# Hybrid attention layer with two gated feed-forward blocks and normalised output

A Trainium2 kernel in Tile, and a series of changes to it. Each change is traced through the code, then its result is given.

The kernel keeps activations transposed, 128 features on the partitions by 512 tokens, and runs a gated feed-forward block, two kinds of attention, a second feed-forward block and a gated output stage. The operands of the large f32 products are split into a high and a low part, and `mm3` adds three tensor-engine products into one PSUM bank; `Weights` streams and splits the weight blocks in a fixed order. In `ffn_seven` the first `PLAIN` blocks are dense while the `todo` list builds form tiles from `h`; the remaining blocks use seven half-size products over those form tiles. During attention `Fill` interleaves projection work with the score, softmax and value steps. Tiles are placed in tagged slots, and the framework's dependency tracking orders the engines and the reuse of each slot.

## The inputs

The reference program's inputs, by name, type and shape:

~~~text
x: float32 [1, 512, 1024]
p: float32 [1, 1, 512, 256]
ffn1_norm: float32 [1, 1024]
ffn1_w1: float32 [1, 1024, 2816]
ffn1_w3: float32 [1, 1024, 2816]
ffn1_w2: float32 [1, 2816, 1024]
mix_norm: float32 [1, 1024]
w_in: float32 [1, 1024, 4888]
cmp_pos_k: float32 [1, 32, 64]
cmp_w1_k: float32 [1, 2048, 128]
cmp_w2_k: float32 [1, 128, 64]
cmp_pos_v: float32 [1, 32, 64]
cmp_w1_v: float32 [1, 2048, 128]
cmp_w2_v: float32 [1, 128, 64]
w_up_nsa: float32 [1, 512, 1024]
w_up_moba: float32 [1, 512, 1024]
w_out: float32 [1, 1024, 1024]
ffn2_norm: float32 [1, 1024]
ffn2_w1: float32 [1, 1024, 2816]
ffn2_w3: float32 [1, 1024, 2816]
ffn2_w2: float32 [1, 2816, 1024]
ple_norm: float32 [1, 1024]
w_ple_gate: float32 [1, 1024, 1024]
w_ple: float32 [1, 256, 1024]
final_norm: float32 [1024]
~~~

## The kernel

This version passes the check below. Parts that the changes do not touch are left out, as marked.

~~~python
from contextlib import ExitStack
import concourse.bass as bass
import concourse.tile as tile
from concourse import mybir
from concourse.masks import make_identity
from concourse._compat import with_exitstack
F32 = mybir.dt.float32
F32R = mybir.dt.float32r
AF = mybir.ActivationFunctionType
ALU = mybir.AluOpType
AX = mybir.AxisListType
P = 128
S = 512
D = 1024
KD = D // P
FF = 2816
NF = FF // P
BIG = 1e30
EPS = 1e-6
NC_BLK = 31
PLAIN = {"a": 6, "b": 5}
class Weights:
    def __init__(self, nc, pools, units, ahead, split):
        self.nc, (self.raw, self.hl) = nc, pools
        self.units, self.ahead, self.nsplit = units, ahead, split
        self.loaded, self.parts, self.at = {}, {}, 0
        self.n_load = self.n_split = 0
        self.out_pool = None
        self.hi_on_pool = set()
        self.pieces = 2
        self.limit = len(units)
    def _load(self):
        u = self.n_load
        ap = self.units[u][1]
        t = self.raw.tile([P, 1024], F32, tag="raw", name=f"raw{u}")
        w = ap.shape[-1]
        if u >= self.pieces:
            self.nc.sync.dma_start(t[:, :w], ap)
        self.loaded[u] = (t, w)
        self.n_load += 1
    def load_piece(self, u, a, b):
        while self.n_load <= u:
            self._load()
        self.nc.sync.dma_start(self.loaded[u][0][:, a:b], self.units[u][1][:, a:b])
    def _split(self):
        u = self.n_split
        while self.n_load <= u:
            self._load()
        t, w = self.loaded.pop(u)
        nc = self.nc
        if len(self.units[u]) > 2:
            hl = self.out_pool.tile([P, 2, 1024], F32R, tag=f"whl{u}", name=f"whl{u}")
        else:
            hl = self.hl.tile([P, 2, 1024], F32R, tag="whl", name=f"whl{u}")
        src, hi, lo = t[:, :w], hl[:, 0, :w], hl[:, 1, :w]
        key = self.units[u][0]
        if key[0] == "wgate":
            both = hl.rearrange("p z c -> p (z c)")[:, :2 * w].rearrange("p (k z c) -> p z k c", z=2, c=24)
            src, hi, lo = src.rearrange("p (k c) -> p k c", c=24), both[:, 0], both[:, 1]
        early = key[0] == "win" and key[1] < 7
        if key[0] in self.hi_on_pool and not early:
            nc.gpsimd.tensor_scalar(hi, src, 1.0, 0.0, op0=ALU.mult, op1=ALU.add)
        else:
            nc.scalar.activation(hi, src, AF.Copy)
        nc.vector.tensor_sub(lo, src, hi.bitcast(F32))
        self.parts[u] = hl
        self.n_split += 1
    def split_piece(self, u, a, b, hl):
        t = self.loaded[u][0]
        self.nc.gpsimd.tensor_scalar(hl[:, 0, a:b], t[:, a:b], 1.0, 0.0, op0=ALU.mult, op1=ALU.add)
        self.nc.vector.tensor_sub(hl[:, 1, a:b], t[:, a:b], hl[:, 0, a:b].bitcast(F32))
    def skip(self, n):
        for u in range(n):
            self.loaded.pop(u)
        self.n_split = self.at = n
        self._split()
    def get(self, key):
        u = self.at
        assert self.units[u][0] == key, (self.units[u][0], key)
        n = len(self.units)
        while self.n_split <= min(u + self.nsplit, n - 1, self.limit):
            if len(self.units[self.n_split]) > 2 and self.out_pool is None:
                break
            self._split()
        while self.n_load <= min(u + self.ahead, n - 1):
            self._load()
        self.at += 1
        return self.parts.pop(u)
    def take(self, key):
        u = self.at
        assert self.units[u][0] == key and self.n_split == u, (self.units[u][0], key)
        while self.n_load <= min(u + 2, len(self.units) - 1):
            self._load()
        self.at = self.n_split = u + 1
        return self.loaded.pop(u)[0]
@with_exitstack
def tile_hybrid_layer(ctx: ExitStack, tc: tile.TileContext, io, out):
    nc = tc.nc
    PSUM = bass.MemoryType.PSUM
    act, dve, pool, pe = nc.scalar, nc.vector, nc.gpsimd, nc.tensor
    def sbuf(stack, name, bufs=1):
        return stack.enter_context(tc.tile_pool(name=name, bufs=bufs, reuse_waits="tile"))
# ... lines 103 to 108 left out
    ps = ctx.enter_context(tc.tile_pool(name="ps", bufs=2, space=PSUM))
    def bank(tag, name):
        return ps.tile([P, 512], F32, tag=tag, name=name, bufs={"s": 3, "po": 1}.get(tag, 2))
# ... lines 112 to 122 left out
    GA, GB = 23, 31
# ... lines 124 to 126 left out
    W5 = [GA + x for x in range(n0 + n1, KD)]
    fill_order = W0 + W1 + list(range(14, 23)) + W5
    units += [win(t) for t in fill_order]
    for d2 in range(4):
# ... lines 131 to 133 left out
    for f in range(NF):
        units += [(("w1b", f), io["w1b"][f])]
        if f < PLAIN["b"]:
            units += [(("w3b", f), io["w3b"][f])]
    for d in range(KD):
# ... lines 139 to 141 left out
    W = Weights(nc, (wraw, whl), units, 4, 2)
    h = [None] * KD
    warm = hp.tile([P, P], F32, tag="h7", name="warm")
    dve.memset(warm, 0.0)
    dummy = cst.tile([P, 1], F32, name="dummy")
    act.activation(dummy, warm[:, 0:1], AF.Copy)
    wb = bank("po", "warm")
    for _ in range(2):
        pe.matmul(wb, lhsT=warm, rhs=warm.unsqueeze(1).to_broadcast([P, 4, P]), start=True, stop=True)
    gain = cst.tile([P, 4, KD], F32, name="gain")
    act.dma_start(gain, io["gains"])
    W.hi_on_pool = {"win"}
    for k in range(KD):
        h[k] = hp.tile([P, S], F32, tag=f"h{k}", name=f"h{k}")
# ... lines 156 to 159 left out
    ident = cst.tile([P, P], F32, name="ident")
    make_identity(nc, ident)
    ones = cst.tile([P, P], F32, name="ones")
    pool.memset(ones, 1.0)
    eps = cst.tile([P, 1], F32, name="eps")
    pool.memset(eps, EPS)
    uh, ul = [None] * KD, [None] * KD
    ssum, last_part = [None], [None]
    def scaled(d, n, squares=True):
        uh[d] = up.tile([P, S], F32R, tag=f"uh{d}", name=f"uh{n}_{d}")
        ul[d] = up.tile([P, S], F32R, tag=f"ul{d}", name=f"ul{n}_{d}")
        g = gain[:, n, d:d + 1]
        last_part[0] = act.activation(uh[d], h[d], AF.Identity, scale=g)
        dve.scalar_tensor_tensor(ul[d], h[d], g, uh[d].bitcast(F32), op0=ALU.mult, op1=ALU.subtract)
        if squares:
            add_squares(d, n)
    def add_squares(d, n):
        if d == 0:
            ssum[0] = nrm.tile([P, S], F32, tag="ssum", bufs=1, name=f"ssum{n}")
            act.activation(ssum[0], h[d], AF.Square)
        else:
            sq = nrm.tile([P, S], F32, tag="sq", name=f"sq{n}_{d}")
            act.activation(sq, h[d], AF.Square)
            dve.tensor_add(ssum[0], ssum[0], sq)
    def norm_rows(n):
        b = bank("t", f"nb{n}")
        pe.matmul(b, lhsT=ones, rhs=ssum[0], start=True, stop=True)
        r = nrm.tile([P, S], F32, tag="R", bufs=1, name=f"R{n}")
        act.activation(r, b, AF.Sqrt, bias=eps, scale=1.0 / D)
        dve.reciprocal(r, r)
        return r
    last_mm = [None]
    def mm3(out_ap, w, ah, al, first, last):
        pe.matmul(out_ap, lhsT=w[:, 0], rhs=ah, start=first, stop=False)
        pe.matmul(out_ap, lhsT=w[:, 0], rhs=al, start=False, stop=False)
        last_mm[0] = pe.matmul(out_ap, lhsT=w[:, 1], rhs=ah, start=False, stop=last)
    def split2(hi, lo, src):
        act.activation(hi, src, AF.Copy)
        dve.tensor_sub(lo, src, hi.bitcast(F32))
    def ffn_seven(sfx, n, PLAIN, again, first=None):
        st = ExitStack()
        gp = sbuf(st, "g" + sfx)
        fp = sbuf(st, "fm" + sfx)
        sp = sbuf(st, "cw" + sfx, 2)
        tp = sbuf(st, "ft" + sfx, 2)
        w1, w3 = io["w1" + sfx], io["w3" + sfx]
        ghl = [None] * NF
        gf = [None] * NF
        H = S // 2
        Q = D // 2
        def parts(t, src):
            act.activation(t[:, 0], src, AF.Copy)
            dve.tensor_sub(t[:, 1], src, t[:, 0].bitcast(F32))
        def gate(f, b1, b3):
            t1 = tp.tile([P, S], F32, tag="t1", name=f"t1{sfx}{f}")
            dve.tensor_mul(t1, b1, R)
            act.activation(t1, t1, AF.Silu)
            if f < PLAIN - 1:
                t3 = tp.tile([P, S], F32, tag="t3", name=f"t3{sfx}{f}")
            else:
                t3 = gf[f] = home(f)
            dve.tensor_mul(t3, b3, R)
            dve.tensor_mul(t3, t3, t1)
            if f < PLAIN - 1:
                ghl[f] = gp.tile([P, 2, S], F32R, tag=f"g{f}", name=f"g{sfx}{f}")
                parts(ghl[f], t3)
        def home(f):
            j = f - (PLAIN - 1)
            if j < 2 * KD:
                return up.tile([P, S], F32, tag=("uh", "ul")[j // KD] + str(j % KD), name=f"gf{sfx}{f}")
            return hp.tile([P, S], F32, tag=f"h{j - 2 * KD}", name=f"gf{sfx}{f}")
# ... lines 231 to 241 left out
        def form_tiles():
            t = fp.tile([P, 4, 2, H], F32R, tag="fa", name="f11")
            f11.extend(t[:, k] for k in range(4))
            for to, c in ((f13, "b"), (f2, "c"), (f42, "d")):
                for x in range(2):
                    t = fp.tile([P, 2, 2, S], F32R, tag=f"f{c}{x}", name=f"f{c}{x}")
                    to.extend(t[:, k] for k in range(2))
        def normal(d):
            dve.scalar_tensor_tensor(h[d], h[d], gain[:, n - 1, d:d + 1], R, op0=ALU.mult, op1=ALU.mult)
        def forms(k):
            if not f11:
                form_tiles()
            a, b = h[k], h[k + 4]
            parts(f11[k], a[:, lo_])
            parts(f2[k], b)
            dve.tensor_sub(a[:, lo_], a[:, lo_], a[:, hi_])
            dve.tensor_sub(a[:, hi_], a[:, hi_], b[:, hi_])
            dve.scalar_tensor_tensor(b[:, hi_], a[:, lo_], -1.0, b[:, hi_], op0=ALU.mult, op1=ALU.subtract)
            dve.tensor_add(b[:, lo_], b[:, lo_], b[:, hi_])
            parts(f13[k], a)
            parts(f42[k], b)
        raw1, raws, sums, s2h, A, B, L, x1, u2, c1, c2, ba, bb, bd = ({} for _ in range(14))
        def load_sums(f):
            if f >= NF:
                return
            t = sums[f] = sp.tile([P, 2, Q], F32, tag="s13", name=f"s13{f}")
            nc.sync.dma_start(t[:, 0], w1[f][:, 0:Q])
            nc.sync.dma_start(t[:, 1], w3[f][:, Q:D])
            pool.dma_start(t, w3[f][:, 0:Q].unsqueeze(1).to_broadcast([P, 2, Q]), accum_op=ALU.add)
        def load_last(f):
            if f >= NF:
                return
            t = raws[f] = sp.tile([P, 2, Q], F32, tag="lr", name=f"lr{f}")
            nc.sync.dma_start(t[:, 1], w3[f][:, Q:D])
        def prep_s2(f):
            t = hp.tile([P, Q], F32, tag=f"h{6 + f % 2}", name=f"s2{f}")
            dve.tensor_add(t, sums[f][:, 1], raw1[f][:, 0:Q])
            s2h[f] = sp.tile([P, 2, Q], F32R, tag="s2h", name=f"s2h{f}")
            act.activation(s2h[f][:, 0], t, AF.Copy)
            dve.tensor_add(raws[f][:, 0], t, raw1[f][:, Q:D])
            dve.tensor_sub(s2h[f][:, 1], t, s2h[f][:, 0].bitcast(F32))
        def high(to, f, src, name):
            t = to[f] = W.hl.tile([P, 2, 1024], F32R, tag="whl", name=f"{name}{f}")
            act.activation(t[:, 0], src, AF.Copy)
        def low(t, src):
            dve.tensor_sub(t[:, 1], src, t[:, 0].bitcast(F32))
        def flat(t):
            return t.rearrange("p a c -> p (a c)")
        def prod(b, w, c0, kind, first):
            fm = form[kind]
            for k in range(4):
                c = slice(c0 + k * P, c0 + (k + 1) * P)
                for wz, z in ((0, 0), (0, 1), (1, 0)):
                    pe.matmul(b, lhsT=w[:, wz, c], rhs=fm(k, z), start=(first and k == 0 and wz + z == 0),
                              stop=(k == 3 and wz == 1), skip_group_check=not first)
        def finish_t(f):
            t = hp.tile([P, H], F32, tag="h5", name=f"t{f}")
            dve.tensor_add(t, bb[f], x1[f])
            c2[f] = tp.tile([P, S], F32, tag="t3", name=f"c2{f}")
            dve.tensor_sub(c2[f][:, hi_], bd[f], t)
        def finish_c12(f):
            dve.tensor_add(c1[f][:, hi_], bb[f], x1[f])
            act.activation(c1[f][:, hi_], c1[f][:, hi_], AF.Silu)
        def finish_c21(f):
            dve.tensor_sub(c2[f][:, lo_], bd[f], u2[f])
            gf[f] = home(f)
            dve.tensor_mul(gf[f], c2[f], c1[f])
        late = iter(range(PLAIN - 1, NF))
        def convert(m, pool_, tag):
            for x in range(m):
                f = next(late, None)
                if f is None:
                    return
                if x == 0:
                    t = pool_.tile([P, m, 2, S], F32R, tag=tag, name=f"g{sfx}{tag}")
                ghl[f] = t[:, x]
                parts(ghl[f], gf[f])
        def up_first(b1, b3):
            ws = [fp.tile([P, 2, 1024], F32R, tag=t, name=f"whl{u}") for u, t in enumerate(("fa", "fb0"))]
            ssum[0] = nrm.tile([P, S], F32, tag="ssum", bufs=1, name="ssum0")
            sqs = []
            with tc.manual_schedule():
                for k in range(KD):
                    if k % 2 == 0:
                        W.split_piece(0, k * P, k * P + 256, ws[0])
                    scaled(k, first, False)
                    if k % 2 == 0:
                        W.split_piece(1, k * P, k * P + 256, ws[1])
                    c = slice(k * P, (k + 1) * P)
                    for b, w in zip((b1, b3), ws):
                        mm3(b, w[:, :, c], uh[k], ul[k], k == 0, k == KD - 1)
                    if k % 2 == 0:
                        sq2 = sp.tile([P, 2, S], F32, tag=("s13", "lr")[k // 4], name=f"sq0_{k}")
                    act.activation(sq2[:, k % 2], h[k], AF.Square)
                    sqs.append(sq2[:, k % 2])
                act.activation(dummy, eps, AF.Sqrt)
                W.skip(2)
                for k in range(1, KD):
                    dve.tensor_add(ssum[0], sqs[0] if k == 1 else ssum[0], sqs[k])
                    if k == 4:
                        W._split()
        W.limit = W.at + 2 * PLAIN - 1
        last = R = None
        todo = [lambda d=d: normal(d) for d in (0, 4, 1, 5, 2, 6, 3, 7)], *([lambda k=k: forms(k)] for k in range(4))
        todo = list(todo)
        for f in range(PLAIN):
            b1, b3 = bank("mm", f"p1{sfx}{f}"), bank("s", f"p3{sfx}{f}")
            if first is not None and f == 0:
                up_first(b1, b3)
            else:
                for b, key in ((b1, "w1"), (b3, "w3")):
                    w = W.get((key + sfx, f))
                    for k in range(KD):
                        c = slice(k * P, (k + 1) * P)
                        mm3(b, w[:, :, c], uh[k], ul[k], k == 0, k == KD - 1)
                    if R is None:
                        with tc.issue_after(last_mm[0].ins):
                            R = norm_rows(sfx)
            if last is not None:
                gate(*last)
            last = (f, b1, b3)
            if R is not None and todo:
                for x in todo.pop(0):
                    x()
            if f == PLAIN - 2:
                for x in range(2):
                    load_sums(PLAIN + x)
                    load_last(PLAIN + x)
        raw1[PLAIN] = W.take(("w1" + sfx, PLAIN))
        high(A, PLAIN, raw1[PLAIN], "wa")
        low(A[PLAIN], raw1[PLAIN])
        prep_s2(PLAIN)
        gate(*last)
        with tc.manual_schedule():
            for f in range(PLAIN, NF + 1):
                now, old, end = f < NF, f > PLAIN, f == NF - 1
                if now:
                    ba[f] = bank("mm", f"pa{sfx}{f}")[:, :H]
                    prod(ba[f], A[f], 0, "b11", True)
                if old and now:
                    finish_t(f - 1)
                    low(L[f - 1], flat(raws[f - 1]))
                    load_last(f + 1)
                if now:
# ... lines 386 to 388 left out
                    xu = hp.tile([P, 2, H], F32, tag=f"h{3 + f % 2}", name=f"xu{f}")
# ... lines 390 to 397 left out
                if now:
                    c1[f] = tp.tile([P, S], F32, tag="t1", name=f"c1{f}")
# ... lines 400 to 441 left out
            for d in range(KD):
                h[d] = hp.tile([P, S], F32, tag=f"h{d}", name=f"hq{d}")
# ... lines 444 to 455 left out
    hs = nc.dram_tensor("h_spill", (P, KD, S), F32).ap()
# ... lines 457 to 462 left out
    Rm = [None]
    def proj(key, name, tag="mm"):
        w = W.get(("win", key))
        b = bank(tag, name)
        for k in range(KD):
            c = slice(k * P, (k + 1) * P)
            mm3(b, w[:, :, c], uh[k], ul[k], k == 0, k == KD - 1)
            yield
        return b
# ... lines 472 to 478 left out
    def q_tile(t, name):
        b = yield from proj(t, name)
        qf = tmp.tile([P, S], F32, tag="f", name=name + "f")
        dve.scalar_tensor_tensor(qf, b, -0.125, Rm[0], op0=ALU.mult, op1=ALU.mult)
        q = qp.tile([P, 2, S], F32R, tag="q", name=name)
        for a in range(2):
            r, o = slice(64 * a, 64 * a + 64), slice(64 - 64 * a, 128 - 64 * a)
            act.activation(q[r, a], qf[r], AF.Copy)
            dve.tensor_sub(q[o, a], qf[r], q[r, a].bitcast(F32))
        return q
    def k_tile(t, name):
        b = yield from proj(t, name)
        kf = tmp.tile([P, S], F32, tag="f", name=name + "f")
        dve.tensor_mul(kf, b, Rm[0])
        kk = kp.tile([P, 2, 2, S], F32R, tag="k", name=name)
        for a in range(2):
            r, o = slice(64 * a, 64 * a + 64), slice(64 - 64 * a, 128 - 64 * a)
            act.activation(kk[r, a, 0], kf[r], AF.Copy)
            dve.tensor_sub(kk[r, a, 1], kf[r], kk[r, a, 0].bitcast(F32))
            pool.dma_start(kk[o, a], kk[r, a])
        return kk
    def v_tile(t, name):
        b = yield from proj(t, name)
        vf = tmp.tile([P, S], F32, tag="f", name=name + "f")
        dve.tensor_mul(vf, b, Rm[0])
        v = kp.tile([P, 4, 2, P], F32R, tag="v", name=name)
# ... lines 505 to 514 left out
    def ga_tile(d):
        b = yield from proj(GA + d, f"ga{d}")
        ga[d] = hp.tile([P, S], F32, tag=f"h{d}", name=f"ga{d}")
        dve.tensor_mul(ga[d], b, Rm[0])
    def drain(gen):
        while True:
            try:
                next(gen)
            except StopIteration as e:
                return e.value
    dist = mc.tile([P, S], F32, name="dist")
    pool.iota(dist, pattern=[[-1, S]], base=384, channel_multiplier=1, allow_small_or_imprecise_dtypes=True)
    pool.affine_select(out=dist, in_=dist, pattern=[[-1, S]], compare_op=ALU.is_ge, fill=BIG, base=384, channel_multiplier=1)
    distc = mc.tile([P, 4, 32], F32, name="distc")
    pool.iota(distc, pattern=[[P, 4], [-16, 32]], base=-31, channel_multiplier=1, allow_small_or_imprecise_dtypes=True)
    pool.affine_select(out=distc, in_=distc, pattern=[[P, 4], [-16, 32]], compare_op=ALU.is_ge, fill=BIG, base=-31, channel_multiplier=1)
    rmask = mc.tile([P, 4], F32, name="rmask")
    pool.memset(rmask, 1.0)
    pool.affine_select(out=rmask, in_=rmask, pattern=[[P, 4]], compare_op=ALU.is_ge, fill=0.0, base=-31, channel_multiplier=1)
    hmask = mc.tile([P, 4], F32, name="hmask")
    pool.memset(hmask, 1.0)
    for sign, base in ((1, 0), (-1, 31)):
        pool.affine_select(out=hmask, in_=hmask, pattern=[[-32 * sign, 4]], compare_op=ALU.is_ge, fill=0.0, base=base, channel_multiplier=sign)
    pos = mc.tile([P, 2, 32], F32, name="pos")
    pool.dma_start(pos, io["pos"])
    cw2 = mc.tile([P, 2, P], F32, name="cw2")
    pool.dma_start(cw2, io["cw2"])
    slope_n = [2.0 ** (-(m + 0.5)) for m in range(8)]
    slope_m = [2.0 ** (-(m + 1.0)) for m in range(8)]
    bias = [hp.tile([P, 4, 4, 32], F32, tag=f"h{6 + g}", name=f"bc{g}") for g in range(2)]
    def cmp_bias(g):
        for hg in range(4):
            pool.tensor_scalar(bias[g][:, :, hg], distc, slope_n[4 * g + hg], 1.0, op0=ALU.mult, op1=ALU.mult)
    def slope_tile(slope, name):
        t = sm.tile([P, S], F32, tag="sd", name=name, bufs=2)
        pool.tensor_scalar(t, dist, slope, 1.0, op0=ALU.mult, op1=ALU.mult)
        return t
    def cmp_in(kv, b):
        f = hp.tile([P, S], F32, tag=f"h{4 + kv}", name=f"cf{kv}")
# ... lines 554 to 556 left out
        xa = ptp.tile([P, 2, 8, 2, 32], F32, tag="pt", name=f"xa{kv}")
        dve.memset(xa[:, :, :, :, 31:32], 0.0)
        for a in range(2):
            for g in range(2):
                for t in range(2):
                    r, o = slice(64 * g, 64 * g + 64), slice(64 * t, 64 * t + 64)
                    pool.tensor_add(xa[o, a, :, g, 0:31], fv[r, t, :, a:a + 31],
                                    pv[r, a, t].unsqueeze(2).to_broadcast([64, 8, 31]))
        return xa
    def cmp_parts(kv, xa):
        x = kp.tile([P, 16, 2, 64], F32R, tag="k", name=f"x{kv}")
        xv = xa.rearrange("p a b g c -> p (a b) (g c)")
        act.activation(x[:, :, 0], xv, AF.Copy)
        dve.tensor_sub(x[:, :, 1], xv, x[:, :, 0].bitcast(F32))
        return x
    def cmp_hidden(kv, x):
# ... lines 573 to 580 left out
        e = cp.tile([64, 2, P], F32, tag="he", name=f"he{kv}", bufs=1)
# ... lines 582 to 586 left out
        tb = bank("t", f"hT{kv}")
        pe.transpose(tb[:, :64], e[:, 0], ident[:64, :64])
        hid = cp.tile([P, 64], F32, tag="hid", name=f"hid{kv}")
        act.activation(hid, tb[:, :64], AF.Copy)
        return hid
    gts = mc.tile([P, 4, 24], F32, name="gates")
    kc = mc.tile([P, 2, 2, 32], F32R, name="kc")
    vcz = mc.tile([P, 2, 4, P], F32R, name="vcz")
    def cmp_finish(hk, hv):
        b = bank("s", "kc")
        pe.matmul(b[:, :64], lhsT=cw2[:, 0], rhs=hk, start=True, stop=True)
        src = b[:, :64].rearrange("p (g c) -> p g c", g=2)
        act.activation(kc[:, :, 0], src, AF.Copy)
        dve.tensor_sub(kc[:, :, 1], src, kc[:, :, 0].bitcast(F32))
        hr = cp.tile([P, 2, 4, 32], F32, tag="hr", name="hr", bufs=1)
        dve.tensor_copy(hr, hv.rearrange("p (g c) -> p g c", g=2).unsqueeze(2).to_broadcast([P, 2, 4, 32]))
        vb = bank("s", "vc")
        for g in range(2):
            pe.matmul(vb[:, g * 64:g * 64 + 64], lhsT=hr[:, g].rearrange("p r c -> p (r c)"), rhs=cw2[:, 1, 0:64], start=True, stop=True)
        vf = tmp.tile([P, 2, 4, 64], F32, tag="f", name="vcf")
        dve.tensor_mul(vf, vb[:, :P].rearrange("p (g d) -> p g d", g=2).unsqueeze(2).to_broadcast([P, 2, 4, 64]),
                       hmask.unsqueeze(1).unsqueeze(3).to_broadcast([P, 2, 4, 64]))
        act.activation(vcz[:, :, :, 0:64], vf, AF.Copy)
        dve.tensor_sub(vcz[:, :, :, 64:P], vf, vcz[:, :, :, 0:64].bitcast(F32))
    def cmp_scores(g, half, q, s):
        bv = bias[g].rearrange("p i h c -> p (i h) c")
        b = bank("mm", f"cs{g}{half}")
        for i in range(2):
            for hg in range(4):
                o = (i * 4 + hg) * 64
                pe.matmul(b[:, o:o + 64], lhsT=q[hg // 2][:, hg % 2, (half * 2 + i) * P:(half * 2 + i + 1) * P],
                          rhs=kc[:, g].rearrange("p a c -> p (a c)"), start=True, stop=True)
                if hg % 2:
                    yield
        bb = b.rearrange("p (r a c) -> p r a c", r=8, a=2)
        r = slice(half * 8, half * 8 + 8)
        dve.tensor_add(s[:, r], bb[:, :, 0], bv[:, r])
        dve.tensor_add(s[:, r], bb[:, :, 1], s[:, r])
    def cmp_soft(g, s):
        mn = sm.tile([P, 16], F32, tag="cmn", name=f"cmn{g}")
        dve.tensor_reduce(mn, s, AX.X, ALU.min)
        dve.tensor_sub(s, s, mn.unsqueeze(2).to_broadcast([P, 16, 32]))
        act.activation(s, s, AF.Exp, scale=-1.0)
        l = sm.tile([P, 16], F32, tag="cl", name=f"cl{g}")
        dve.tensor_reduce(l, s, AX.X, ALU.add)
        dve.reciprocal(l, l)
        lv = l.rearrange("p (i h) -> p i h", i=4)
        dve.tensor_mul(lv, lv, gts[:, :, 12 * g:12 * g + 12:3])
        dve.tensor_mul(lv, lv, rmask.unsqueeze(2).to_broadcast([P, 4, 4]))
        dve.tensor_mul(s, s, l.unsqueeze(2).to_broadcast([P, 16, 32]))
    def cmp_probs(g, s, t):
        b = bank("t", f"ct{g}")
        sv = s.rearrange("p (i h) c -> p i (h c)", i=4)
        for i in range(4):
            pe.transpose(b[:, i * P:(i + 1) * P], sv[:, i], ident)
        act.activation(t[:, 0], b, AF.Copy)
        dve.tensor_sub(t[:, 1], b, t[:, 0].bitcast(F32))
    JG = [(0, 0, 4), (1, 0, 3), (2, 0, 2), (3, 2, 1)]
    last_exp = [None]
    class Branch:
        def __init__(self, name, q, k, v, slope, gate, head, cmp_, first, last):
            self.name, self.q, self.k, self.v, self.slope = name, q, k, v, slope
            self.gate, self.head, self.cmp, self.first, self.last = gate, head, cmp_, first, last
            self.p = self.pair = self.kk = None
        def stats(self):
            self.p = [None] * 4
            self.mn = sm.tile([P, 4], F32, tag="mn", name=self.name + "mn")
            self.l = sm.tile([P, 4], F32, tag="l", name=self.name + "l")
        def soft(self, i, b):
            w = (i + 1) * P
            p = self.p[i] = pp.tile([P, w], F32, tag=f"p{i}", name=f"{self.name}p{i}")
            dve.tensor_tensor_reduce(out=p, in0=b, in1=self.slope[:, 384 - P * i:], scale=1.0, scalar=3e38,
                                     op0=ALU.add, op1=ALU.min, accum_out=self.mn[:, i:i + 1])
            last_exp[0] = act.activation(p, p, AF.Exp, scale=-1.0, bias=self.mn[:, i:i + 1], accum_out=self.l[:, i:i + 1])
        def scores(self, i):
            if i == 3 and self.p is None:
# ... lines 663 to 682 left out
        def probs(self, x):
# ... lines 684 to 689 left out
            t = ptp.tile([P, 2, S], F32R, tag="pt", name=f"{n}pt{x}")
# ... lines 691 to 697 left out
        def values(self, x):
# ... lines 699 to 707 left out
            if x == 2 and self.last:
# ... lines 709 to 714 left out
                t = tmp.tile([P, S], F32, tag="f", name=head["name"] + "e")
                act.activation(t[r], po[q], AF.Copy)
                dve.tensor_add(o[r], po[r], t[r])
    o_n = [op_.tile([P, S], F32, tag=f"on{t}", name=f"on{t}") for t in range(4)]
    o_m = [op_.tile([P, S], F32, tag=f"om{t}", name=f"om{t}") for t in range(4)]
# ... lines 720 to 729 left out
    gf = tmp.tile([48, S], F32, tag="f", name="gf")
# ... lines 731 to 736 left out
    gv = gb_[:, 0:256].rearrange("p (i c) -> p i c", i=4)
    act.activation(gts, gv[:, :, 24:48], AF.Copy)
    dve.tensor_add(gts, gv[:, :, 0:24], gts)
    act.activation(gts, gts, AF.Sigmoid)
    q1 = drain(q_tile(4, "q1"))
    hk = cmp_hidden(0, xk)
    next(hk)
# ... lines 744 to 749 left out
    next(hv)
    q2 = drain(q_tile(7, "q2"))
    hv = drain(hv)
    for g in range(2):
        cmp_bias(g)
    got = {}
    def filler(tiles):
        for t in tiles:
            if isinstance(t, str):
                if t == "cf":
                    cmp_finish(hk, hv)
                elif t[:2] == "cs":
                    g, half = int(t[2]), int(t[3])
                    if half == 0:
                        got[t[:3]] = tmp.tile([P, 16, 32], F32, tag="f", name=f"cp{g}")
                    yield from cmp_scores(g, half, [q2, got[8]] if g else [q0, q1], got[t[:3]])
                    if half:
                        cmp_soft(g, got[t[:3]])
                else:
                    g = int(t[2])
                    cmp_probs(g, got[f"cs{g}"], pcs[g])
            elif t >= GA:
                yield from ga_tile(t - GA)
            elif t == 8:
                got[t] = yield from q_tile(t, f"q{t}")
            elif t == 9:
                got[t] = yield from k_tile(t, "kB")
            elif t == 10:
                got[t] = yield from v_tile(t, "vB")
            else:
                kind = (t - 11) % 3
                got[t] = yield from (q_tile, k_tile, v_tile)[kind](t, f"m{t}")
            yield
    def chunks(tiles):
        return sum((5 if t[:2] == "cs" else 1) if isinstance(t, str) else 9 + (2 if t in (6, 10) or (11 <= t < 23 and (t - 11) % 3 == 2) else 0) for t in tiles)
    class Fill:
        def __init__(self, tiles, slots, front=0):
            self.gen, self.n, self.slots, self.done, self.k = filler(tiles), chunks(tiles), slots, 0, 0
            self.front = front
        def __call__(self):
            self.k += 1
            want = self.front * min(self.k, 8) // 8 + (self.n - self.front) * self.k // self.slots
            while self.done < want:
                next(self.gen, None)
                self.done += 1
        def finish(self):
            for _ in self.gen:
                pass
    hist = [None, None]
    def step(br, fill):
        old = hist.pop(0)
        hist.append(br)
        if br is not None:
            br.scores(3)
        fill()
        if old is not None:
            old.probs(0)
        if br is not None:
            br.scores(2)
        fill()
        if old is not None:
            old.probs(1)
        if br is not None:
            br.scores(1)
        if old is not None:
            old.values(0)
        fill()
        if old is not None:
            old.probs(2)
        if br is not None:
            br.scores(0)
        if old is not None:
            old.values(1)
        fill()
        if old is not None:
            old.values(2)
    def nsa_group(g, q, kk, v, pc, fill, at_end=None):
        for hg in range(4):
            m = 4 * g + hg
            sl = slope_tile(slope_n[m], f"sn{m}")
            head = {"name": f"n{m}", "half": m % 2, "o": o_n[m // 2]}
            brs = [Branch(f"n{m}{br}", q[hg // 2][:, hg % 2], kk[:, br], v[:, :, br], sl, 3 * m + 1 + br, head,
                          (vcz[:, g, hg], pc) if br == 1 else None, br == 0, br == 1) for br in range(2)]
            brs[0].pair, brs[0].kk = brs[1], kk
            for br in brs:
                step(br, fill)
    pcs = [cp.tile([P, 2, S], F32R, tag="pc", name=f"pc{g}") for g in range(2)]
    f0 = Fill(["cf", W0[0], "cs00", W0[1], "cs01", W0[2], "cp0", "cs10", W0[3], "cs11", W0[4], "cp1"] + W0[5:], 32, 12)
    nsa_group(0, [q0, q1], kA, vA, pcs[0], f0)
    f0.finish()
    f1 = Fill(W1, 32)
    nsa_group(1, [q2, got[8]], got[9], got[10], pcs[1], f1)
    f1.finish()
    for t in range(4):
        fl = Fill(list(range(14 + 3 * t, 17 + 3 * t)) if t < 3 else W5, 8)
        q, kk, v = (got[11 + 3 * t + x] for x in range(3))
        for a in range(2):
            m = 2 * t + a
            head = {"name": f"m{m}", "half": a, "o": o_m[t]}
            step(Branch(f"m{m}", q[:, a], kk[:, a], v[:, :, a], slope_tile(slope_m[m], f"sm{m}"), None, head, None, True, True), fl)
        fl.finish()
    gbq, dnp = [], []
    def gb_tile(d):
        b = yield from proj(GB + d, f"gb{d}")
        t = (dnp[0] if d else op_).tile([P, S], F32, tag="gb", name=f"gb{d}")
        dve.tensor_mul(t, b, Rm[0])
        gbq.append(t)
    g0 = gb_tile(0)
    def f2():
        for _ in range(2):
            next(g0, None)
# ... lines 861 to 868 left out
    for t in range(8):
        oh.append(dp.tile([P, S], F32R, tag=f"oh{t}", name=f"oh{t}"))
        ol.append(dp.tile([P, S], F32R, tag=f"ol{t}", name=f"ol{t}"))
# ... lines 872 to 877 left out
    def up_tile(w, e, o0, name):
        b = bank("s" if o0 else "t", name)
        for k in range(4):
            c = slice((e * 4 + k) * P, (e * 4 + k + 1) * P)
            mm3(b, w[:, :, c], oh[o0 + k], ol[o0 + k], k == 0, k == 3)
        return b
    for d2 in range(4):
# ... lines 885 to 894 left out
        for e in range(2):
# ... lines 896 to 900 left out
            mh.append(dp.tile([P, S], F32R, tag=f"mh{d}", name=f"mh{d}"))
            ml.append(dp.tile([P, S], F32R, tag=f"ml{d}", name=f"ml{d}"))
            split2(mh[d], ml[d], t)
            h[d] = hp.tile([P, S], F32, tag=f"h{d}", name=f"hr{d}")
            act.dma_start(h[d], hs[:, d, :])
    hs2 = nc.dram_tensor("h_spill2", (P, KD, S), F32).ap()
# ... lines 907 to 918 left out
    pThl = pTp.tile([P, 2, 2, S], F32R, name="pThl")
    ptr = ExitStack()
    pT = sbuf(ptr, "pT").tile([P, 2, S], F32, name="pT")
    pool.dma_start(pT, io["pT"])
    for k in range(2):
        split2(pThl[:, k, 0], pThl[:, k, 1], pT[:, k])
    ptr.close()
    ffn_seven("b", 3, PLAIN["b"], hs2)
    rp = sbuf(ctx, "wres")
    lp = sbuf(ctx, "pl", 2)
    hn_p = sbuf(ctx, "hn")
    fg = hn_p.tile([P, D], F32, name="fg")
    pool.dma_start(fg, io["fgain"].to_broadcast([P, D]))
    W.out_pool = rp
    W.nsplit = 3
    hn = [hn_p.tile([P, D], F32, tag=f"hn{i}", name=f"hn{i}") for i in range(4)]
    pl = [hn_p.tile([P, D], F32, tag=f"pl{i}", name=f"plv{i}") for i in range(4)]
    wp = [W.get(("ple", k)) for k in range(2)]
    for i in range(4):
        t = slice(i * P, (i + 1) * P)
        for e in range(2):
            c = slice(e * 512, e * 512 + 512)
            b = bank("mm" if e else "s", f"pl{i}{e}")
            for k in range(2):
                wh, wl = wp[k][:, 0], wp[k][:, 1]
                pe.matmul(b, lhsT=pThl[:, k, 0, t], rhs=wh[:, c], start=(k == 0), stop=False)
                pe.matmul(b, lhsT=pThl[:, k, 0, t], rhs=wl[:, c], start=False, stop=False)
                pe.matmul(b, lhsT=pThl[:, k, 1, t], rhs=wh[:, c], start=False, stop=(k == 1))
            (act.copy if e else dve.tensor_copy)(pl[i][:, c], b)
    nb = bank("t", "nbl")
    for i in range(4):
        pe.matmul(nb[:, 2 * i:2 * i + 2], lhsT=ssum[0][:, i * P:(i + 1) * P], rhs=ones[:, 0:2], start=True, stop=True)
    rn = hn_p.tile([P, 8], F32, name="rn")
    act.activation(rn, nb[:, 0:8], AF.Sqrt, bias=eps, scale=1.0 / D)
    dve.reciprocal(rn, rn)
    for i in range(4):
        for e in range(2):
            b = bank("t" if e else "po", f"ht{i}{e}")
            for k in range(4):
                pe.transpose(b[:, k * P:(k + 1) * P], h[4 * e + k][:, i * P:(i + 1) * P], ident)
            (act.copy if e else dve.tensor_copy)(hn[i][:, e * 512:e * 512 + 512], b)
    wg = [W.get(("wpg", k)) for k in range(KD)]
    fin = hn_p.tile([P, 4, 8], F32, name="fin")
    for i in range(4):
        t = slice(i * P, (i + 1) * P)
        ss, r = fin[:, i, 6:7], fin[:, i, 7:8]
        parts = [(0, 512), (512, 1024)] if i < 3 else [(0, 512), (512, 768), (768, 1024)]
        for e, (c0, c1) in enumerate(parts):
            c, n = slice(c0, c1), c1 - c0
            b = bank("mm" if e % 2 else "s", f"pg{i}{e}")[:, :n]
            for k in range(KD):
                wh, wl = wg[k][:, 0], wg[k][:, 1]
                pe.matmul(b, lhsT=uh[k][:, t], rhs=wh[:, c], start=(k == 0), stop=False)
                pe.matmul(b, lhsT=uh[k][:, t], rhs=wl[:, c], start=False, stop=False)
                pe.matmul(b, lhsT=ul[k][:, t], rhs=wh[:, c], start=False, stop=(k == KD - 1))
            gt = lp.tile([P, 512], F32, tag="gt", name=f"gt{i}{e}")[:, :n]
            last_sig = act.activation(gt, b, AF.Sigmoid, scale=rn[:, 2 * i:2 * i + 1])
            if i == 3 and e == 2:
                with tc.issue_after(last_sig.ins):
                    act.activation(fin[:, 0, 5:6], eps, AF.Sqrt)
            dve.tensor_mul(gt, gt, pl[i][:, c])
            dve.tensor_add(hn[i][:, c], hn[i][:, c], gt)
            act.activation(gt, hn[i][:, c], AF.Square, accum_out=fin[:, i, e:e + 1])
            dve.tensor_mul(hn[i][:, c], hn[i][:, c], fg[:, c])
            if e < len(parts) - 1:
                dve.scalar_tensor_tensor(ss, fin[:, i, e:e + 1], 1.0 / D, ss if e else eps, op0=ALU.mult, op1=ALU.add)
        act.activation(r, fin[:, i, e:e + 1], AF.Sqrt, bias=ss, scale=1.0 / D)
        dve.reciprocal(r, r)
        act.activation(hn[i][:, 0:512], hn[i][:, 0:512], AF.Copy, scale=r)
        dve.tensor_scalar(hn[i][:, 512:1024], hn[i][:, 512:1024], r, None, op0=ALU.mult)
        nc.sync.dma_start(out[t, 512:1024], hn[i][:, 512:1024])
        act.dma_start(out[t, 0:512], hn[i][:, 0:512])
def _layout(inputs):
    import numpy as np
    a = {k: np.asarray(v) for k, v in inputs.items()}
    c = np.ascontiguousarray
    L = {}
    def cols(w):
        k, n = w.shape[0] // P, w.shape[1] // P
        return c(w.reshape(k, P, n, P).transpose(2, 1, 0, 3).reshape(n, P, k * P))
    L["xT"] = c(a["x"][0].T.reshape(KD, P, S).transpose(1, 0, 2))
    L["pT"] = c(a["p"][0, 0].T.reshape(2, P, S).transpose(1, 0, 2))
# ... lines 1001 to 1025 left out
def kernel(**inputs):
# ... lines 1027 to 1030 left out
    L = _layout(inputs)
    nc = _bacc.Bacc("TRN2", target_bir_lowering=False, num_devices=1)
    arrays, io = {}, {}
    for name, a in L.items():
        arrays[f"in_{name}"] = a
        io[name] = nc.dram_tensor(f"in_{name}", a.shape, _mybir.dt.from_np(a.dtype), kind="ExternalInput").ap()
    out = nc.dram_tensor("out_0", (S, D), F32, kind="ExternalOutput").ap()
# ... lines 1038 to 1042 left out
~~~

## The check

Each version is built for the chip and then run in the instruction-level simulator with its race detector on. The run must end, and the outputs must be finite and agree with the reference within bounds. A version can fail by a data race (a PSUM bank conflict among them), a semaphore race, a deadlock, NaN or inf, wrong values, a read of memory that it has not written, or a refusal by the build. The simulator fills memory that was never written with NaN and refuses most reads of bytes that still belong to an earlier tile. Tile gives a tile its slot at its first write; tiles of one tag take their slots in the order in which the code first writes them, while other ready work may be reordered; a deadlock over slots is found when the kernel is built.

## Change 1, to the kernel above

~~~diff
--- before.py
+++ after.py
@@ -18,7 +18,7 @@
 BIG = 1e30
 EPS = 1e-6
 NC_BLK = 31
-PLAIN = {"a": 6, "b": 5}
+PLAIN = {"a": 6, "b": 4}
 class Weights:
     def __init__(self, nc, pools, units, ahead, split):
         self.nc, (self.raw, self.hl) = nc, pools
@@ -149,6 +149,7 @@
     for _ in range(2):
         pe.matmul(wb, lhsT=warm, rhs=warm.unsqueeze(1).to_broadcast([P, 4, P]), start=True, stop=True)
     gain = cst.tile([P, 4, KD], F32, name="gain")
+    eps = cst.tile([P, 1], F32, name="eps")
     act.dma_start(gain, io["gains"])
     W.hi_on_pool = {"win"}
     for k in range(KD):
@@ -161,7 +162,6 @@
     make_identity(nc, ident)
     ones = cst.tile([P, P], F32, name="ones")
     pool.memset(ones, 1.0)
-    eps = cst.tile([P, 1], F32, name="eps")
     pool.memset(eps, EPS)
     uh, ul = [None] * KD, [None] * KD
     ssum, last_part = [None], [None]
@@ -183,10 +183,16 @@
             dve.tensor_add(ssum[0], ssum[0], sq)
     def norm_rows(n):
         b = bank("t", f"nb{n}")
-        pe.matmul(b, lhsT=ones, rhs=ssum[0], start=True, stop=True)
+        for i in range(4):
+            pe.matmul(b[:, 2 * i:2 * i + 2], lhsT=ssum[0][:, i * P:(i + 1) * P], rhs=ones[:, 0:2], start=True, stop=True)
+        c = nrm.tile([P, P], F32, tag="rc", bufs=1, name=f"rc{n}")[:, 0:8]
+        act.activation(c, b[:, 0:8], AF.Sqrt, bias=eps, scale=1.0 / D)
+        dve.reciprocal(c, c)
+        rb = bank("t", f"rb{n}")
+        for i in range(4):
+            pe.transpose(rb[:, i * P:(i + 1) * P], c[:, 2 * i:2 * i + 1].to_broadcast([P, P]), ident)
         r = nrm.tile([P, S], F32, tag="R", bufs=1, name=f"R{n}")
-        act.activation(r, b, AF.Sqrt, bias=eps, scale=1.0 / D)
-        dve.reciprocal(r, r)
+        act.activation(r, rb, AF.Copy)
         return r
     last_mm = [None]
     def mm3(out_ap, w, ah, al, first, last):
@@ -360,7 +366,7 @@
             if last is not None:
                 gate(*last)
             last = (f, b1, b3)
-            if R is not None and todo:
+            while R is not None and len(todo) >= PLAIN - f:
                 for x in todo.pop(0):
                     x()
             if f == PLAIN - 2:
@@ -535,6 +541,7 @@
     pool.memset(hmask, 1.0)
     for sign, base in ((1, 0), (-1, 31)):
         pool.affine_select(out=hmask, in_=hmask, pattern=[[-32 * sign, 4]], compare_op=ALU.is_ge, fill=0.0, base=base, channel_multiplier=sign)
+    mc.tile([P, 80], F32, name="room")
     pos = mc.tile([P, 2, 32], F32, name="pos")
     pool.dma_start(pos, io["pos"])
     cw2 = mc.tile([P, 2, P], F32, name="cw2")
@@ -934,6 +941,11 @@
     hn = [hn_p.tile([P, D], F32, tag=f"hn{i}", name=f"hn{i}") for i in range(4)]
     pl = [hn_p.tile([P, D], F32, tag=f"pl{i}", name=f"plv{i}") for i in range(4)]
     wp = [W.get(("ple", k)) for k in range(2)]
+    def residual(i, e):
+        b = bank("t" if i % 2 else "po", f"ht{i}{e}")
+        for k in range(4):
+            pe.transpose(b[:, k * P:(k + 1) * P], h[4 * e + k][:, i * P:(i + 1) * P], ident)
+        (act.copy if i % 2 else dve.tensor_copy)(hn[i][:, e * 512:e * 512 + 512], b)
     for i in range(4):
         t = slice(i * P, (i + 1) * P)
         for e in range(2):
@@ -945,24 +957,21 @@
                 pe.matmul(b, lhsT=pThl[:, k, 0, t], rhs=wl[:, c], start=False, stop=False)
                 pe.matmul(b, lhsT=pThl[:, k, 1, t], rhs=wh[:, c], start=False, stop=(k == 1))
             (act.copy if e else dve.tensor_copy)(pl[i][:, c], b)
+        residual(i, 0)
     nb = bank("t", "nbl")
     for i in range(4):
         pe.matmul(nb[:, 2 * i:2 * i + 2], lhsT=ssum[0][:, i * P:(i + 1) * P], rhs=ones[:, 0:2], start=True, stop=True)
     rn = hn_p.tile([P, 8], F32, name="rn")
     act.activation(rn, nb[:, 0:8], AF.Sqrt, bias=eps, scale=1.0 / D)
     dve.reciprocal(rn, rn)
-    for i in range(4):
-        for e in range(2):
-            b = bank("t" if e else "po", f"ht{i}{e}")
-            for k in range(4):
-                pe.transpose(b[:, k * P:(k + 1) * P], h[4 * e + k][:, i * P:(i + 1) * P], ident)
-            (act.copy if e else dve.tensor_copy)(hn[i][:, e * 512:e * 512 + 512], b)
     wg = [W.get(("wpg", k)) for k in range(KD)]
     fin = hn_p.tile([P, 4, 8], F32, name="fin")
     for i in range(4):
         t = slice(i * P, (i + 1) * P)
         ss, r = fin[:, i, 6:7], fin[:, i, 7:8]
         parts = [(0, 512), (512, 1024)] if i < 3 else [(0, 512), (512, 768), (768, 1024)]
+        if i:
+            residual(i, 1)
         for e, (c0, c1) in enumerate(parts):
             c, n = slice(c0, c1), c1 - c0
             b = bank("mm" if e % 2 else "s", f"pg{i}{e}")[:, :n]
~~~

The change lowers PLAIN["b"] to 4, drains todo with a while loop, computes norm_rows on eight columns before transposing, and interleaves the final transposes through residual. Two things are to be checked: whether the while loop runs every forms(k) before prod reads the form tiles, and whether residual writes both halves of every hn[i] before dve.tensor_add reads them.

`todo` has five entries, one of `normal` calls and four of `forms`. In "b", `R` exists at f = 0, where 5 >= 4 and then 4 >= 4 pop two entries; f = 1, 2 and 3 pop one each at 3 >= 3, 2 >= 2 and 1 >= 1. In "a", with PLAIN 6, passes f = 1 to 5 pop one each. The list is empty before the first `prod`, so every form tile is written.

`residual(i, e)` is now the only code that fills `hn[i]` from the transposes, 512 columns per call. `residual(i, 0)` is called for i = 0 to 3 in the `pl` loop. The other half is called under `if i:`, which admits i = 1, 2 and 3. No line calls `residual(0, 1)`.

`hn[0]` receives its slot when columns 0 to 511 are copied in. At i = 0, e = 1, `dve.tensor_add(hn[i][:, c], hn[i][:, c], gt)` reads columns 512 to 1023, which still hold bytes of a tile from the closed `ffn_seven` pools. On a chip, the first 128 tokens would lose that half of their residual.

Verdict: it reads memory that it has not written, or goes out of bounds.

Result: the version read memory that it had not written, or went out of bounds.

~~~text
RuntimeError: Attempt to read data for sbuf tensor hn0_10809 (id: 1288) accessed memory that's potentially conflicting with
  - gbs13_9975 (line 322, id: 1192)
~~~

## Change 2, to the kernel above

~~~diff
--- before.py
+++ after.py
@@ -18,7 +18,7 @@
 BIG = 1e30
 EPS = 1e-6
 NC_BLK = 31
-PLAIN = {"a": 6, "b": 5}
+PLAIN = {"a": 5, "b": 4}
 class Weights:
     def __init__(self, nc, pools, units, ahead, split):
         self.nc, (self.raw, self.hl) = nc, pools
@@ -183,10 +183,16 @@
             dve.tensor_add(ssum[0], ssum[0], sq)
     def norm_rows(n):
         b = bank("t", f"nb{n}")
-        pe.matmul(b, lhsT=ones, rhs=ssum[0], start=True, stop=True)
+        for i in range(4):
+            pe.matmul(b[:, 2 * i:2 * i + 2], lhsT=ssum[0][:, i * P:(i + 1) * P], rhs=ones[:, 0:2], start=True, stop=True)
+        c = nrm.tile([P, 8], F32, tag="rc", bufs=1, name=f"rc{n}")
+        act.activation(c, b[:, 0:8], AF.Sqrt, bias=eps, scale=1.0 / D)
+        dve.reciprocal(c, c)
+        rb = bank("t", f"rb{n}")
+        for i in range(4):
+            pe.transpose(rb[:, i * P:(i + 1) * P], c[:, 2 * i:2 * i + 1].to_broadcast([P, P]), ident)
         r = nrm.tile([P, S], F32, tag="R", bufs=1, name=f"R{n}")
-        act.activation(r, b, AF.Sqrt, bias=eps, scale=1.0 / D)
-        dve.reciprocal(r, r)
+        act.activation(r, rb, AF.Copy)
         return r
     last_mm = [None]
     def mm3(out_ap, w, ah, al, first, last):
@@ -318,6 +324,7 @@
                 parts(ghl[f], gf[f])
         def up_first(b1, b3):
             ws = [fp.tile([P, 2, 1024], F32R, tag=t, name=f"whl{u}") for u, t in enumerate(("fa", "fb0"))]
+            odd = sp.tile([P, S], F32, tag="s2h", name="odd")
             ssum[0] = nrm.tile([P, S], F32, tag="ssum", bufs=1, name="ssum0")
             sqs = []
             with tc.manual_schedule():
@@ -334,12 +341,16 @@
                         sq2 = sp.tile([P, 2, S], F32, tag=("s13", "lr")[k // 4], name=f"sq0_{k}")
                     act.activation(sq2[:, k % 2], h[k], AF.Square)
                     sqs.append(sq2[:, k % 2])
+                    if k == 5:
+                        pool.tensor_add(odd, sqs[1], sqs[3])
                 act.activation(dummy, eps, AF.Sqrt)
+                pool.tensor_add(odd, odd, sqs[5])
+                pool.tensor_add(odd, odd, sqs[7])
                 W.skip(2)
-                for k in range(1, KD):
-                    dve.tensor_add(ssum[0], sqs[0] if k == 1 else ssum[0], sqs[k])
-                    if k == 4:
-                        W._split()
+                for k in range(2, KD, 2):
+                    dve.tensor_add(ssum[0], sqs[0] if k == 2 else ssum[0], sqs[k])
+                W._split()
+                dve.tensor_add(ssum[0], ssum[0], odd)
         W.limit = W.at + 2 * PLAIN - 1
         last = R = None
         todo = [lambda d=d: normal(d) for d in (0, 4, 1, 5, 2, 6, 3, 7)], *([lambda k=k: forms(k)] for k in range(4))
@@ -608,21 +619,22 @@
                        hmask.unsqueeze(1).unsqueeze(3).to_broadcast([P, 2, 4, 64]))
         act.activation(vcz[:, :, :, 0:64], vf, AF.Copy)
         dve.tensor_sub(vcz[:, :, :, 64:P], vf, vcz[:, :, :, 0:64].bitcast(F32))
-    def cmp_scores(g, half, q, s):
+    def cmp_scores(g, q):
+        s = tmp.tile([P, 16, 32], F32, tag="f", name=f"cp{g}")
         bv = bias[g].rearrange("p i h c -> p (i h) c")
-        b = bank("mm", f"cs{g}{half}")
-        for i in range(2):
-            for hg in range(4):
-                o = (i * 4 + hg) * 64
-                pe.matmul(b[:, o:o + 64], lhsT=q[hg // 2][:, hg % 2, (half * 2 + i) * P:(half * 2 + i + 1) * P],
-                          rhs=kc[:, g].rearrange("p a c -> p (a c)"), start=True, stop=True)
-                if hg % 2:
-                    yield
-        bb = b.rearrange("p (r a c) -> p r a c", r=8, a=2)
-        r = slice(half * 8, half * 8 + 8)
-        dve.tensor_add(s[:, r], bb[:, :, 0], bv[:, r])
-        dve.tensor_add(s[:, r], bb[:, :, 1], s[:, r])
-    def cmp_soft(g, s):
+        for half in range(2):
+            b = bank("mm", f"cs{g}{half}")
+            for i in range(2):
+                for hg in range(4):
+                    o = (i * 4 + hg) * 64
+                    pe.matmul(b[:, o:o + 64], lhsT=q[hg // 2][:, hg % 2, (half * 2 + i) * P:(half * 2 + i + 1) * P],
+                              rhs=kc[:, g].rearrange("p a c -> p (a c)"), start=True, stop=True)
+                    if hg % 2:
+                        yield
+            bb = b.rearrange("p (r a c) -> p r a c", r=8, a=2)
+            r = slice(half * 8, half * 8 + 8)
+            dve.tensor_add(s[:, r], bb[:, :, 0], bv[:, r])
+            dve.tensor_add(s[:, r], bb[:, :, 1], s[:, r])
         mn = sm.tile([P, 16], F32, tag="cmn", name=f"cmn{g}")
         dve.tensor_reduce(mn, s, AX.X, ALU.min)
         dve.tensor_sub(s, s, mn.unsqueeze(2).to_broadcast([P, 16, 32]))
@@ -634,6 +646,7 @@
         dve.tensor_mul(lv, lv, gts[:, :, 12 * g:12 * g + 12:3])
         dve.tensor_mul(lv, lv, rmask.unsqueeze(2).to_broadcast([P, 4, 4]))
         dve.tensor_mul(s, s, l.unsqueeze(2).to_broadcast([P, 16, 32]))
+        return s
     def cmp_probs(g, s, t):
         b = bank("t", f"ct{g}")
         sv = s.rearrange("p (i h) c -> p i (h c)", i=4)
@@ -758,13 +771,9 @@
             if isinstance(t, str):
                 if t == "cf":
                     cmp_finish(hk, hv)
-                elif t[:2] == "cs":
-                    g, half = int(t[2]), int(t[3])
-                    if half == 0:
-                        got[t[:3]] = tmp.tile([P, 16, 32], F32, tag="f", name=f"cp{g}")
-                    yield from cmp_scores(g, half, [q2, got[8]] if g else [q0, q1], got[t[:3]])
-                    if half:
-                        cmp_soft(g, got[t[:3]])
+                elif t in ("cs0", "cs1"):
+                    g = int(t[2])
+                    got[t] = yield from cmp_scores(g, [q2, got[8]] if g else [q0, q1])
                 else:
                     g = int(t[2])
                     cmp_probs(g, got[f"cs{g}"], pcs[g])
@@ -781,7 +790,7 @@
                 got[t] = yield from (q_tile, k_tile, v_tile)[kind](t, f"m{t}")
             yield
     def chunks(tiles):
-        return sum((5 if t[:2] == "cs" else 1) if isinstance(t, str) else 9 + (2 if t in (6, 10) or (11 <= t < 23 and (t - 11) % 3 == 2) else 0) for t in tiles)
+        return sum((9 if t[:2] == "cs" else 1) if isinstance(t, str) else 9 + (2 if t in (6, 10) or (11 <= t < 23 and (t - 11) % 3 == 2) else 0) for t in tiles)
     class Fill:
         def __init__(self, tiles, slots, front=0):
             self.gen, self.n, self.slots, self.done, self.k = filler(tiles), chunks(tiles), slots, 0, 0
@@ -834,7 +843,7 @@
             for br in brs:
                 step(br, fill)
     pcs = [cp.tile([P, 2, S], F32R, tag="pc", name=f"pc{g}") for g in range(2)]
-    f0 = Fill(["cf", W0[0], "cs00", W0[1], "cs01", W0[2], "cp0", "cs10", W0[3], "cs11", W0[4], "cp1"] + W0[5:], 32, 12)
+    f0 = Fill(["cf", W0[0], W0[1], "cs0", W0[2], "cp0", "cs1", "cp1"] + W0[3:], 32, 12)
     nsa_group(0, [q0, q1], kA, vA, pcs[0], f0)
     f0.finish()
     f1 = Fill(W1, 32)
~~~

The change lowers both PLAIN values, computes norm_rows on eight columns, sums odd squares on pool, and merges each group's compressed scores into one cmp_scores pass. Two things are to be checked: whether cmp_probs fills pcs[0] before the branch that reads it, and whether every entry of todo is popped within the PLAIN iterations so that all form tiles are written.

`cmp_probs(g, got[f"cs{g}"], pcs[g])` writes `pcs[0]` at "cp0", and the list names "cs0" earlier, whose `cmp_scores` returns `s` after both halves. The branch holding `pc` is `br == 1`, pushed by the second `step`; `hist` keeps two, so its `values` calls fall in the fourth. The projections beside it consume "win" units, behind units 0 and 1 that `W.skip(2)` passes over in the first `ffn_seven`. That earlier call decides.

There `todo` has one entry of `normal` calls and four of `forms`, five in all. The test is still `if R is not None and todo:`, one pop per pass. With PLAIN 5 and `up_first` taking f = 0, `R` is set at f = 1, so f = 1 to 4 pop four entries. `forms(3)` never runs.

`f11` took the "fa" slot, which `up_first` had given to `whl0`, when `forms(0)` wrote it. `forms(0)` to `forms(2)` fill three of its four 512-element parts. The first "b11" `prod` steps k to 3 and reads the fourth, where `whl0` bytes remain. A chip would use them as activations.

Verdict: it reads memory that it has not written, or goes out of bounds.

Result: the version read memory that it had not written, or went out of bounds.

~~~text
RuntimeError: Attempt to read data for sbuf tensor f11_432 (id: 68) accessed memory that's potentially conflicting with
  - whl0_134 (line 326, id: 22)
~~~

## Change 3, to the kernel above

~~~diff
--- before.py
+++ after.py
@@ -183,10 +183,16 @@
             dve.tensor_add(ssum[0], ssum[0], sq)
     def norm_rows(n):
         b = bank("t", f"nb{n}")
-        pe.matmul(b, lhsT=ones, rhs=ssum[0], start=True, stop=True)
+        for i in range(4):
+            pe.matmul(b[:, 2 * i:2 * i + 2], lhsT=ssum[0][:, i * P:(i + 1) * P], rhs=ones[:, 0:2], start=True, stop=True)
+        c = nrm.tile([P, 8], F32, tag="rc", bufs=1, name=f"rc{n}")
+        act.activation(c, b[:, 0:8], AF.Sqrt, bias=eps, scale=1.0 / D)
+        dve.reciprocal(c, c)
+        rb = bank("t", f"rb{n}")
+        for i in range(4):
+            pe.transpose(rb[:, i * P:(i + 1) * P], c[:, 2 * i:2 * i + 1].to_broadcast([P, P]), ident)
         r = nrm.tile([P, S], F32, tag="R", bufs=1, name=f"R{n}")
-        act.activation(r, b, AF.Sqrt, bias=eps, scale=1.0 / D)
-        dve.reciprocal(r, r)
+        act.activation(r, rb, AF.Copy)
         return r
     last_mm = [None]
     def mm3(out_ap, w, ah, al, first, last):
~~~

The change makes norm_rows reduce ssum into eight PSUM columns, take the reciprocal root there, and broadcast it across partitions by transposes into rb. Two things are to be checked: whether rb holds each token's scale in its own column on every partition, and whether the two "t" banks that norm_rows now takes can always be granted beside the tag's other users.

`ssum[0]` has features on partitions and 512 tokens on columns. For each i, the matmul with `lhsT=ssum[0][:, i * P:(i + 1) * P]` puts the sum for token i·128 + p on partition p, in columns 2i and 2i + 1. The four outputs fill exactly the eight columns that the Sqrt reads. The Trainium skill's PSUM page says a start flag clears bits and not data; nothing accumulates later, so the columns survive.

The transpose input `c[:, 2 * i:2 * i + 1].to_broadcast([P, P])` holds c[p, 2i] at every column j. Its transpose puts c[p, 2i] at row j, column p, for every j. So `rb` carries the scale of token i·128 + p in column i·128 + p on all 128 partitions, and the Copy moves it to `r`.

Tag "t" has two banks. `nb` has one reader, the Sqrt, which waits for the four matmuls, for `eps` and for the "rc" slot, last read by the transposes of an earlier call. The transposes into `rb` need `c`, so that read of `nb` is done before `rb` can be first written. `rb` is the next tile of the tag, so a bank is free and no circle can form.

Verdict: it passes the check.

Result: the version passed the check.
